# A change to a kernel

A Trainium2 kernel in raw Bass for eight cores. Each change is traced through the code before it is run; then its result is given, and at the end why.

## The inputs

From the reference program:

~~~python
D_MODEL = 1024
BATCH = 16
SEQ = 2048
DEPTH = 2
N_A_LAYERS = DEPTH // 2
N_B_LAYERS = DEPTH - N_A_LAYERS
LRU_WIDTH = 1344
LRU_BLOCKS = 8
LRU_BLOCK_DIM = LRU_WIDTH // LRU_BLOCKS
LRU_CONV_WIDTH = 4
RG_C = 8.0
N_HEADS = 16
N_KV_HEADS = 2
HEAD_DIM = 64
GROUP = N_HEADS // N_KV_HEADS
ROPE_DIM = HEAD_DIM // 4
ROPE_THETA = 500000.0
WINDOW = 128
BLOCK = 128
D_FF = 3 * D_MODEL
FFN_CONV_WIDTH = 3
EPS = 1e-6
MAX_POS_OFFSET = 4096
MASK_VALUE = -1e30
def setup_inputs(seed: int = 0) -> dict:
    key = jax.random.key(seed)
    ks = jax.random.split(key, 32)
    f32 = jnp.float32
    def nrm(k, shape, fan_in):
        return jax.random.normal(k, shape, f32) * (fan_in ** -0.5)
    def gain(k, shape):
        return 1.0 + 0.05 * jax.random.normal(k, shape, f32)
    def bias(k, shape):
        return 0.02 * jax.random.normal(k, shape, f32)
    x = jax.random.normal(ks[0], (BATCH, SEQ, D_MODEL), f32)
    offsets = jax.random.randint(ks[1], (BATCH, 1), 0, MAX_POS_OFFSET, dtype=jnp.int32)
    positions = (offsets + jnp.arange(SEQ, dtype=jnp.int32)[None, :]).astype(jnp.int32)
    u = jax.random.uniform(ks[2], (N_A_LAYERS, LRU_WIDTH), f32, minval=0.9, maxval=0.999)
    s_a = u ** (1.0 / RG_C)
    lam = jnp.log(s_a) - jnp.log1p(-s_a)
    qkv_w = N_HEADS * HEAD_DIM
    kv_w = N_KV_HEADS * HEAD_DIM
    return {
        "x": x,
        "positions": positions,
        "a_norm": gain(ks[3], (N_A_LAYERS, D_MODEL)),
        "a_w_gate": nrm(ks[4], (N_A_LAYERS, D_MODEL, LRU_WIDTH), D_MODEL),
        "a_w_in": nrm(ks[5], (N_A_LAYERS, D_MODEL, LRU_WIDTH), D_MODEL),
        "a_conv_w": nrm(ks[6], (N_A_LAYERS, LRU_CONV_WIDTH, LRU_WIDTH), LRU_CONV_WIDTH),
        "a_conv_b": bias(ks[7], (N_A_LAYERS, LRU_WIDTH)),
        "a_w_rg": nrm(ks[8], (N_A_LAYERS, LRU_BLOCKS, LRU_BLOCK_DIM, LRU_BLOCK_DIM), LRU_BLOCK_DIM),
        "a_b_rg": bias(ks[9], (N_A_LAYERS, LRU_WIDTH)),
        "a_w_ig": nrm(ks[10], (N_A_LAYERS, LRU_BLOCKS, LRU_BLOCK_DIM, LRU_BLOCK_DIM), LRU_BLOCK_DIM),
        "a_b_ig": bias(ks[11], (N_A_LAYERS, LRU_WIDTH)),
        "a_lam": lam,
        "a_w_out": nrm(ks[12], (N_A_LAYERS, LRU_WIDTH, D_MODEL), LRU_WIDTH),
        "kv_norm": gain(ks[13], (D_MODEL,)),
        "w_k": nrm(ks[14], (D_MODEL, kv_w), D_MODEL),
        "w_v": nrm(ks[15], (D_MODEL, kv_w), D_MODEL),
        "k_norm": gain(ks[16], (HEAD_DIM,)),
        "b_norm": gain(ks[17], (N_B_LAYERS, D_MODEL)),
        "b_w_q": nrm(ks[18], (N_B_LAYERS, D_MODEL, qkv_w), D_MODEL),
        "q_norm": gain(ks[19], (N_B_LAYERS, HEAD_DIM)),
        "sinks": 0.5 * jax.random.normal(ks[20], (N_B_LAYERS, N_HEADS), f32),
        "b_w_o": nrm(ks[21], (N_B_LAYERS, qkv_w, D_MODEL), qkv_w),
        "f_norm": gain(ks[22], (DEPTH, D_MODEL)),
        "f_w_up": nrm(ks[23], (DEPTH, D_MODEL, 2 * D_FF), D_MODEL),
        "f_conv_w": nrm(ks[24], (DEPTH, FFN_CONV_WIDTH, 2 * D_FF), FFN_CONV_WIDTH),
        "f_conv_b": bias(ks[25], (DEPTH, 2 * D_FF)),
        "f_w_down": nrm(ks[26], (DEPTH, D_FF, D_MODEL), D_FF),
    }
~~~

## The kernel

This version passes the check below. Parts that the changes do not touch are left out, as marked.

~~~python
import numpy as np
import concourse.bass as bass
import concourse.mybir as mybir
from contextlib import ExitStack
from concourse.bass_utils import run_bass_kernel_spmd
F32 = mybir.dt.float32
BF16 = mybir.dt.bfloat16
I32 = mybir.dt.int32
AF = mybir.ActivationFunctionType
ALU = mybir.AluOpType
NCORES = 8
D = 1024
S = 2048
NSEQ = 2
T = 512
NT = S // T
NB = T // 128
KD = D // 128
LW = 1344
LWP = 1408
NJ = LWP // 128
LBLK = 168
FF = 3072
NPAIR = FF // 128
NH = 16
HD = 64
NCH = KD + 1
EPS = 1e-6
ROPE_DIM = 16
NF = ROPE_DIM // 2
NPC = 128 // NF
ROPE_THETA = 500000.0
TWO_PI = float(2 * np.pi)
NG = 4
NW = 5
TAB_EXP = "natural_log_exp_and_others"
TAB_GELU = "gelu_apprx_tanh_and_others"
def gate_tile_list():
    tiles = []
    for j in range(NJ):
        c0, c1 = j * 128, min(j * 128 + 128, LW)
        b0, b1 = c0 // LBLK, (c1 - 1) // LBLK
        r0, r1 = b0 * LBLK, (b1 + 1) * LBLK
        tiles.append(list(range(r0 // 128, (r1 - 1) // 128 + 1)))
    return tiles
GT = gate_tile_list()
NGT = sum(len(g) for g in GT)
RI_AT = [2 * 128 * 128 * sum(len(g) for g in GT[:j]) for j in range(NJ + 1)]
def attn_jobs(t):
    jobs = []
    for i in range(NB):
        nb = t * NB + i
        kbs = [kb for kb in (nb - 1, nb) if kb >= 0]
        for g in range(2):
            for hg in range(2):
                for n, kb in enumerate(kbs):
                    jobs.append((i, g, hg, n, kb, len(kbs)))
    return jobs
WROWS = {"w_in": 704, "w_gate": 704, "w_ri": 2 * NGT * 8, "w_out": 704, "w_up0": 3072, "w_down0": 1536,
         "w_k": 64, "w_v": 64, "w_q": 512, "w_o": 512, "w_up1": 3072, "w_down1": 1536}
PIECE = {"w_in": 256, "w_gate": 256, "w_ri": 560, "w_out": 352, "w_up0": 512, "w_down0": 384,
         "w_k": 64, "w_v": 64, "w_q": 512, "w_o": 512, "w_up1": 512, "w_down1": 384}
def pieces(n):
    return [(r, min(PIECE[n], WROWS[n] - r)) for r in range(0, WROWS[n], PIECE[n])]
FIRST_CASTS = [("w_in", 0), ("w_in", 1), ("w_gate", 0), ("w_ri", 0), ("w_in", 2), ("w_gate", 1), ("w_gate", 2),
               ("w_out", 0), ("w_out", 1)]
LATER_CASTS = ([("w_up0", 0), ("w_up0", 1), ("w_up0", 2), ("w_up0", 3), ("w_up0", 4), ("w_up0", 5)]
               + [("w_down0", i) for i in range(4)] + [("w_k", 0), ("w_v", 0), ("w_q", 0), ("w_o", 0)]
               + [("w_up1", i) for i in range(6)] + [("w_down1", i) for i in range(4)])
def head_of(light, s, t):
    squares = [("lsq", s, t, light, KD - 1)] if light == "a" else [("lsq", s, t, light, None)]
    norm = [("lnorm", s, t, light)]
    products = [("kxn", s, t), ("lxn", s, t, light)] if light == "a" else [("lxn", s, t, light)]
    return squares, norm, products
# ... lines 75 to 109 left out
    def chain(n):
        return ([("proj", s, t, n)] if n < NCH else []) + ([("ms", s, t, n - 1)] if 0 <= n - 1 < NCH else []) + (
            [("rot", s, t, n - 2)] if 0 <= n - 2 < NCH else [])
# ... lines 113 to 118 left out
    for at, two in zip(steps, jobs):
# ... lines 120 to 125 left out
def jobs_in_twos(t):
    n = len(attn_jobs(t))
    return [(jn, jn + 1) for jn in range(0, n, 2)]
def sums_of(values, t):
    jobs = attn_jobs(t)
    return [("normo",) + u[1:] for u in values if jobs[u[3]][3] == jobs[u[3]][5] - 1]
def merge(a, b):
    out = []
    ia = ib = 0
    while ia < len(a) or ib < len(b):
        if ib >= len(b) or (ia < len(a) and (ia + 1) * len(b) <= (ib + 1) * len(a)):
            out.append(a[ia])
            ia += 1
        else:
            out.append(b[ib])
            ib += 1
    return out
def schedule():
    order = [("xload", 0, 0)] + [("x", 0, 0, blk) for blk in range(NB)] + [("xload", 1, 0)]
    order += [("lsq", 0, 0, "r", None), ("lnorm", 0, 0, "r"), ("lxn", 0, 0, "r")]
    n_slots = 4 * NT * 2 // 2 + 1
    for k in range(n_slots):
        light = ("r" if (k // 2) % 2 == 0 else "a", k % 2, k // 4) if k < n_slots - 1 else None
# ... lines 149 to 167 left out
        for step in range(32):
# ... lines 169 to 183 left out
                order += plan.get(step + 0.5, [])
            if ffn and l == 0 and step > NPAIR:
                order.append(("lsq", s, t, "a", step - NPAIR - 1))
            if k == 0 and step % 3 == 2:
                order.append(("cast", 1))
            if k in (1, 2) and step % 4 == 1:
                order.append(("cast", 1))
        if k == 2:
            order.append(("cast", len(LATER_CASTS)))
        head = []
        nxt = None
        if k + 1 < n_slots - 1:
# ... lines 196 to 229 left out
                n_sq += 1
            body = out
        order += body
    return order
def build_program():
    nc = bass.Bass("TRN2", target_bir_lowering=False)
    es = ExitStack()
    order = schedule()
    def dram_in(name, shape, dt=F32):
        return nc.dram_tensor(name, list(shape), dt, kind="ExternalInput").ap()
    def dram_tmp(name, shape, dt):
        return nc.dram_tensor(name, list(shape), dt, kind="Internal").ap()
    x_d = dram_in("x", [NSEQ, S, D])
    pos_d = dram_in("pos", [NSEQ, S], I32)
    y_d = nc.dram_tensor("y", [NSEQ, S, D], F32, kind="ExternalOutput").ap()
    wf = {n: dram_in(n, [r, 2048]) for n, r in WROWS.items()}
    wb = {n: dram_tmp(n + "_b", [r, 2048], BF16).rearrange("r c -> (r c)") for n, r in WROWS.items()}
# ... lines 247 to 253 left out
    identf_d = dram_in("ident_f", [128, 128])
    cmat_d = dram_in("cmat", [128, 3 * 128])
    invf_d = dram_in("invf", [128, 1])
    ARENA = 53200 * 4
    arena_t = es.enter_context(nc.sbuf_tensor("arena", [128, ARENA // 4], F32))
    base = nc.sbuf_base - ARENA
    place = {"at": base}
    def buf(name, shape, dtype):
        size = int(np.prod(shape)) * (4 if dtype in (F32, I32) else 2)
        tensor = nc.alloc_sbuf_tensor_at(name, [128] + list(shape), dtype, offset=place["at"])
        place["at"] += (size + 31) // 32 * 32
        assert place["at"] <= base + ARENA, name
        return tensor[:]
    h = [buf(f"h{s}", [KD, T], F32) for s in range(NSEQ)]
    identf = buf("identf", [128], F32)
    cmat = buf("cmat_s", [3, 128], BF16)
# ... lines 270 to 290 left out
    wup_s = [buf(f"wup{i}", [KD, 2, 128], BF16) for i in range(3)]
    wd_s = [buf(f"wd{i}", [NPAIR, 128], BF16) for i in range(2)]
    f_xn = buf("fxn", [KD, T], BF16)
    f_rstd = buf("frstd", [T], F32)
    at = place["at"]
    f_sq = buf("fsq", [KD, T], BF16)
    PC = NSEQ * S // NPC
# ... lines 298 to 306 left out
    at = place["at"]
# ... lines 308 to 310 left out
    lw = [buf(f"lw{i}", [NJ * 128], BF16) for i in range(NW)]
    l_xn = buf("lxn", [KD, T], BF16)
    l_rstd = buf("lrstd", [T], F32)
    yo = [buf(f"yo{i}", [2, 512], F32) for i in range(2)]
    Ct = buf("Ct", [T], BF16)
    St = buf("St", [T], F32)
    one = place["at"]
# ... lines 318 to 325 left out
    end = place["at"]
# ... lines 327 to 337 left out
    p_s = [buf(f"pT{i}", [T], BF16) for i in range(4)]
    assert place["at"] <= end
    place["at"] = end
    psum_t = es.enter_context(nc.psum_tensor("psum", [128, 8 * 512], F32))
    ps = [psum_t[:, b * 512:(b + 1) * 512] for b in range(8)]
    def semaphore(name):
        return es.enter_context(nc.semaphore(name))
    bank_full = [semaphore(f"bank_full{b}") for b in range(8)]
    bank_free = [semaphore(f"bank_free{b}") for b in range(8)]
    const_in = semaphore("const_in")
    cmat_in = semaphore("cmat_in")
    cst_set = semaphore("cst_set")
    rder_step = semaphore("rder_step")
    rder_act = semaphore("rder_act")
    sk_set = semaphore("sk_set")
    skb_set = semaphore("skb_set")
    cast_done = {(n, i): semaphore(f"cast_{n}_{i}") for n in WROWS for i in range(len(pieces(n)))}
    xin_in = [semaphore(f"xin_in{i}") for i in range(NB)]
    yo_out = [semaphore(f"yo_out{i}") for i in range(2)]
    lsq_full = semaphore("lsq_full")
    fsq_full = semaphore("fsq_full")
    lrstd_full = semaphore("lrstd_full")
    frstd_full = semaphore("frstd_full")
    lxn_full = semaphore("lxn_full")
    kxn_full = semaphore("kxn_full")
    fxn_full = semaphore("fxn_full")
    rstd_ln = semaphore("rstd_ln")
    lw_in = [semaphore(f"lw_in{i}") for i in range(NW)]
    acc_full = semaphore("acc_full")
    rtail_full = semaphore("rtail_full")
    rhalo_step = semaphore("rhalo_step")
    conv_step = semaphore("conv_step")
    xr_full = semaphore("xr_full")
    tuh_full = semaphore("tuh_full")
    a_full = semaphore("a_full")
    a2_full = semaphore("a2_full")
    sqrt_full = semaphore("sqrt_full")
    u_full = semaphore("u_full")
    y_full = semaphore("y_full")
    state_full = semaphore("state_full")
    ob_full = semaphore("ob_full")
    wup_in = [semaphore(f"wup_in{i}") for i in range(3)]
    wd_in = [semaphore(f"wd_in{i}") for i in range(2)]
    facc_full = semaphore("facc_full")
    ftail_full = semaphore("ftail_full")
    fhalo_step = semaphore("fhalo_step")
    tap_full = semaphore("tap_full")
    halo_full = semaphore("halo_full")
    gelu_full = semaphore("gelu_full")
    actb_full = semaphore("actb_full")
    posi_in = semaphore("posi_in")
    rope_step = semaphore("rope_step")
    sin_full = semaphore("sin_full")
    rope_out = semaphore("rope_out")
    rope_set = semaphore("rope_set")
    rope_in = semaphore("rope_in")
    qsq_full = semaphore("qsq_full")
    rq_ln = semaphore("rq_ln")
    rq_full = semaphore("rq_full")
    head_step = semaphore("head_step")
    rot_full = semaphore("rot_full")
    prob_full = semaphore("prob_full")
    mask_full = semaphore("mask_full")
    pt_free = semaphore("pt_free")
    rec_ln = semaphore("rec_ln")
    rec_full = semaphore("rec_full")
    def cw(j, i):
        return recc[:, j, i:i + 1]
    N_CONST = 7
    nth, kinds = {}, {}
    for u in order:
        nth[u] = kinds.get(u[0], 0)
# ... lines 410 to 421 left out
        elif u[0] in ("lnorm", "fnorm"):
# ... lines 423 to 428 left out
    def before(kind, u):
        i = where[u]
        while i > 0:
            i -= 1
            if order[i][0] == kind:
                return order[i]
        return None
    where = {u: i for i, u in enumerate(order)}
    lw_list, lw_no = [], {}
    for u in order:
        need = []
        if u[0] == "rin":
            need = [("w_in", u[3] * 128 * 1024, 1024)]
        elif u[0] == "rgate":
            need = [("w_gate", u[3] * 128 * 1024, 1024), ("w_ri", RI_AT[u[3]], 256 * len(GT[u[3]]))]
        elif u[0] == "rout":
            need = [("w_out", u[3] * 128 * NJ * 128, NJ * 128)]
        elif u[0] == "proj":
            need = [("w_k", 0, 1024)] if u[3] == 0 else [("w_q", (u[3] - 1) * 128 * 1024, 1024)]
        elif u[0] == "vproj":
            need = [("w_v", 0, 1024)]
        elif u[0] == "oproj":
            need = [("w_o", u[3] * 128 * 1024, 1024)]
        for i, (n, first, cols) in enumerate(need):
            lw_no[(u, i)] = len(lw_list)
            lw_list.append((u, i, n, first, cols))
    bank_of = {}
    bank_uses = [0] * 8
    def tensor_program(pe):
        pe.wait_ge(const_in, 16 * N_CONST)
        pe.wait_ge(cmat_in, 16)
        ring = {"n": 0}
        def take(b, key):
            n = bank_uses[b]
            bank_uses[b] = n + 1
            bank_of[key] = (b, n + 1)
            if n > 0:
                pe.wait_ge(bank_free[b], n)
            return ps[b]
        def light_bank():
            ring["n"] += 1
            return 4 + (ring["n"] - 1) % 4
        def light_weight(u, i):
            n = lw_no[(u, i)]
            pe.wait_ge(lw_in[n % NW], 16 * (n // NW + 1))
            return lw[n % NW].rearrange("p (a b) -> p a b", b=128)
        for u in order:
            kind = u[0]
            if kind == "x":
                _, s, t, blk = u
                pe.wait_ge(xin_in[blk], 16 * (nth[u] // NB + 1))
                for half in range(2):
                    b = light_bank()
# ... lines 482 to 527 left out
            elif kind == "rgate":
# ... lines 529 to 535 left out
                w = light_weight(u, 1)
                pe.wait_ge(xr_full, NJ * (nth[("rin", s, t, 0)] // NJ) + max(GT[j]) + 1)
                for half, key in enumerate(("rg", "ig")):
                    b = light_bank()
# ... lines 540 to 554 left out
            elif kind == "up":
                _, s, l, t, c = u
                n = nth[u]
                w = wup_s[n % 3]
                pe.wait_ge(wup_in[n % 3], 16 * (n // 3 + 1))
                for g in range(2):
                    b = 2 * (c % 2) + g
                    bk = take(b, u + (g,))
# ... lines 563 to 567 left out
            elif kind in ("down0", "down"):
                _, s, l, t, m = u
                n = nth[u]
                b = m % 4
                if kind == "down0":
                    take(b, ("down", s, l, t, m))
                    pe.wait_ge(wd_in[n % 2], 16 * (n // 2 + 1))
                for k in range(NPAIR // 2) if kind == "down0" else range(NPAIR // 2, NPAIR):
                    if m == 0:
                        pe.wait_ge(actb_full, gelu_no[(s, l, t, k)] + 1)
# ... lines 578 to 602 left out
            elif kind == "ms":
                _, s, t, n = u
                bk = take(6, u)
                pe.wait_ge(qsq_full, nth[("proj", s, t, n)] + 1)
                pe.matmul(bk, bones_bf, head_s[n % 5]["qsq"], start=True, stop=True).then_inc(bank_full[6])
            elif kind == "rot":
# ... lines 609 to 665 left out
    def scalar_program(act):
        now = {"table": ""}
        def table(name):
            if now["table"] != name:
                act.preload_act_table_set(name)
                now["table"] = name
# ... lines 672 to 679 left out
        def rstd_of(u, rstd, full, n_used, used):
            b, n = bank_of[u]
            table(TAB_EXP)
            if n_used:
                act.wait_ge(used, n_used)
            act.wait_ge(bank_full[b], n)
            act.activation(out=rstd, in_=ps[b], func=AF.Ln, bias=CE, scale=1.0 / D).then_inc(bank_free[b])
            act.wait_ge(bank_free[b], n)
            act.activation(out=rstd, in_=rstd, func=AF.Exp, scale=-0.5).then_inc(full)
        n_rec = 0
        for u in order:
            kind = u[0]
            if kind == "xload":
# ... lines 693 to 699 left out
                for blk in range(NB):
                    act.dma_start(out=xin[blk], in_=x_d[s, t * T + blk * 128:t * T + (blk + 1) * 128, :]).then_inc(xin_in[blk], 16)
            elif kind == "x":
                _, s, t, blk = u
# ... lines 704 to 707 left out
            elif kind == "o":
                _, s, t, blk = u
                b, n = bank_of[u + (0,)]
                act.wait_ge(bank_full[b], n)
                if nth[u] >= 2:
                    act.wait_ge(yo_out[blk % 2], 16 * (nth[u] // 2))
                act.activation(out=yo[blk % 2][:, 0, :], in_=ps[b], func=AF.Copy).then_inc(bank_free[b])
            elif kind == "store":
                _, s, t, blk = u
                for half in range(2):
# ... lines 718 to 847 left out
            elif kind == "ms":
# ... lines 849 to 851 left out
                table(TAB_EXP)
                act.wait_ge(bank_full[b], nn)
                act.activation(out=rq, in_=ps[b], func=AF.Ln, bias=CE, scale=1.0 / HD).then_inc(bank_free[b])
                act.wait_ge(bank_free[b], nn)
                act.activation(out=rq, in_=rq, func=AF.Exp, scale=-0.5).then_inc(rq_full)
            elif kind == "prob":
# ... lines 858 to 879 left out
    def vector_program(dve):
        for col, val in ((0, EPS), (1, 0.25), (2, 1.0), (3, -float(np.pi))):
            dve.memset(cst[:, col:col + 1], val).then_inc(cst_set)
        dve.wait_ge(const_in, 16 * N_CONST)
        dve.wait_ge(rder_act, 2)
        for i, (in0, mul) in enumerate(((tmpc, -4.0), (recc[:, :, 5], 0.5), (recc[:, :, 6], 0.5))):
            dve.tensor_scalar(out=rder[:, i, :], in0=in0, scalar1=mul, scalar2=None, op0=ALU.mult,
# ... lines 887 to 890 left out
        def add_to_h(u, s, m):
            b, n = bank_of[u]
            dve.wait_ge(bank_full[b], n)
            dve.tensor_tensor(out=h[s][:, m, :], in0=ps[b], in1=h[s][:, m, :], op=ALU.add).then_inc(bank_free[b])
        def normalise(s, gi, xn, rstd, full):
            for k in range(KD):
                dve.scalar_tensor_tensor(out=xn[:, k, :], in0=h[s][:, k, :], scalar=gains[:, gi, k:k + 1], in1=rstd,
                                         op0=ALU.mult, op1=ALU.mult).then_inc(full)
        for u in order:
# ... lines 900 to 906 left out
            elif kind == "o":
                _, s, t, blk = u
                b, n = bank_of[u + (1,)]
                dve.wait_ge(bank_full[b], n)
                if nth[u] >= 2:
                    dve.wait_ge(yo_out[blk % 2], 16 * (nth[u] // 2))
                dve.tensor_copy(out=yo[blk % 2][:, 1, :], in_=ps[b]).then_inc(bank_free[b])
            elif kind == "kxn":
                _, s, t = u
                dve.wait_ge(lrstd_full, nth[("lnorm", s, t, "a")] + 1)
# ... lines 917 to 932 left out
            elif kind == "fxn":
                _, s, l, t = u
                dve.wait_ge(frstd_full, nth[("fnorm", s, l, t)] + 1)
                last = before("up", u)
                if last is not None:
# ... lines 938 to 940 left out
            elif kind == "rin":
# ... lines 942 to 947 left out
                for i in range(2):
                    dve.scalar_tensor_tensor(out=acc[:, 1 + i:T], in0=bk[:, 0:T - 1 - i], scalar=cw(j, 2 - i),
                                             in1=acc[:, 1 + i:T], op0=ALU.mult, op1=ALU.add).then_inc(conv_step)
                    n_cv += 1
                    dve.wait_ge(conv_step, n_cv)
# ... lines 953 to 997 left out
            elif kind == "ropecalc":
# ... lines 999 to 1005 left out
                for i, off in enumerate((0.5, 0.75)):
# ... lines 1007 to 1021 left out
                    dve.wait_ge(rope_step, n_rope)
                    dve.scalar_tensor_tensor(out=zz, in0=zz, scalar=0.0, in1=zz, op0=ALU.is_lt, op1=ALU.add).then_inc(rope_step)
                    n_rope += 1
            elif kind == "ms":
# ... lines 1026 to 1029 left out
                dve.wait_ge(rq_full, nth[u] + 1)
                dve.wait_ge(qsq_full, nth[("proj", s, t, n)] + 1)
                dve.scalar_tensor_tensor(out=hs["qnb"], in0=ps[b], scalar=gain, in1=hs["rq"], op0=ALU.mult,
                                         op1=ALU.mult).then_inc(bank_free[b])
            elif kind == "rot":
# ... lines 1035 to 1037 left out
                if n == 0:
                    dve.wait_ge(rope_in, 128 * (nth[("rope", s, t)] + 1))
                dve.wait_ge(bank_full[b], nn)
                dve.tensor_tensor(out=hs["qsq"], in0=ps[b], in1=St, op=ALU.mult).then_inc(bank_free[b])
                dve.tensor_tensor(out=hs["qnb"], in0=hs["qnb"], in1=Ct, op=ALU.mult).then_inc(head_step)
                n_hs += 1
                dve.wait_ge(bank_free[b], nn)
                dve.wait_ge(head_step, n_hs)
                out = Kf[s][t % 2] if n == 0 else qrot[:, n - 1, :]
                dve.tensor_tensor(out=out, in0=hs["qnb"], in1=hs["qsq"], op=ALU.add).then_inc(rot_full)
            elif kind == "normo":
                _, s, t, jn = u
# ... lines 1050 to 1056 left out
                                  in0=ps[b][:, 0:256].rearrange("p (a b) -> p a b", a=2),
                                  in1=rec.rearrange("p (a b) -> p a b", a=2), op=ALU.mult).then_inc(bank_free[b])
    def gpsimd_program(pool):
        def cast(n, i):
            r, rr = pieces(n)[i]
            dst = wb[n].rearrange("(r c) -> r c", c=2048)[r:r + rr, :].rearrange("(a b) c -> b a c", b=4)
            src = wf[n][r:r + rr, :].rearrange("(a b) c -> b a c", b=4)
            pool.dma_start(out=dst, in_=src).then_inc(cast_done[(n, i)], 16)
        pool.dma_start(out=cmat, in_=cmat_d.rearrange("p (a b) -> p a b", a=3)).then_inc(cmat_in, 16)
        pool.wait_ge(const_in, 16 * N_CONST)
        for blk in range(NB):
            pool.wait_ge(xin_in[blk], 16)
        for n, i in FIRST_CASTS:
            cast(n, i)
        n_cast = n_rh = n_fh = 0
        for u in order:
            kind = u[0]
            if kind == "ropecalc":
                pool.memset(Ct, 1.0).then_inc(rope_set)
                pool.memset(St, 0.0).then_inc(rope_set)
            if kind == "cast":
                for _ in range(u[1]):
                    if n_cast < len(LATER_CASTS):
                        cast(*LATER_CASTS[n_cast])
                        n_cast += 1
            elif kind == "rhalo":
                _, s, t = u
                pool.wait_ge(rtail_full, nth[("rin", s, t - 1, NJ - 1)] + 1)
                last = before("rin", u)
                pool.wait_ge(xr_full, nth[last] + 1)
                tl = tails_r[s]
                def tap(out, x, w):
                    pool.tensor_tensor(out=out, in0=tl[:, :, x], in1=recc[:, :, w], op=ALU.mult).then_inc(rhalo_step)
# ... lines 1090 to 1096 left out
                for out, add in ((0, 0), (1, 1), (0, 2)):
                    pool.wait_ge(rhalo_step, n_rh)
                    pool.tensor_tensor(out=hal_r[:, :, out], in0=hal_r[:, :, out], in1=hal_t[:, :, add],
                                       op=ALU.add).then_inc(rhalo_step)
                    n_rh += 1
            elif kind == "rexp":
# ... lines 1103 to 1110 left out
            elif kind == "rsqrt":
                _, s, t, grp = u
                for j in grp:
                    n = exp_no[(s, t, j)]
                    pool.wait_ge(sqrt_full, n + 1)
                    pool.wait_ge(tuh_full, nth[("rgate", s, t, j)] + 1)
                    pool.tensor_tensor(out=tu_s[j % NG], in0=tu_s[j % NG], in1=s2_s[j % NG], op=ALU.mult).then_inc(u_full)
            elif kind == "rscan":
# ... lines 1119 to 1123 left out
            elif kind == "fhalo":
                _, s, l, t = u
                pool.wait_ge(ftail_full, 2 * nth[("up", s, l, t - 1, NPAIR - 1)] + 2)
                T0, T1 = tails_f[s][l][:, :, 0], tails_f[s][l][:, :, 1]
                pool.tensor_tensor(out=hal[:, :, 1], in0=T1, in1=ffnc[:, l, :, 0], op=ALU.mult).then_inc(fhalo_step)
                pool.tensor_tensor(out=hal[:, :, 0], in0=T1, in1=ffnc[:, l, :, 1], op=ALU.mult).then_inc(fhalo_step)
                pool.tensor_tensor(out=hal2, in0=T0, in1=ffnc[:, l, :, 0], op=ALU.mult).then_inc(fhalo_step)
                n_fh += 3
                pool.wait_ge(fhalo_step, n_fh)
                pool.tensor_tensor(out=hal[:, :, 0], in0=hal[:, :, 0], in1=hal2, op=ALU.add).then_inc(fhalo_step)
                n_fh += 1
                pool.wait_ge(fhalo_step, n_fh)
            elif kind == "up":
                _, s, l, t, c = u
                if t > 0:
                    acc = agv[nth[u] % 4]
                    pool.wait_ge(tap_full, 2 * nth[u] + 2)
                    pool.tensor_tensor(out=acc[:, :, 0:2], in0=acc[:, :, 0:2], in1=hal[:, c:48:NPAIR, :],
                                       op=ALU.add).then_inc(halo_full)
            elif kind == "gelu":
                _, s, l, t, cs = u
                for c in cs:
                    up = ("up", s, l, t, c)
                    acc = agv[nth[up] % 4]
                    pool.wait_ge(gelu_full, gelu_no[(s, l, t, c)] + 1)
                    b, n = bank_of[up + (1,)]
                    pool.wait_ge(bank_free[b], n)
                    if t > 0:
                        pool.wait_ge(halo_full, halo_no[up] + 1)
                    pool.tensor_tensor(out=actb[:, c, :], in0=acc[:, 0, :], in1=acc[:, 1, :], op=ALU.mult).then_inc(actb_full)
            elif kind == "prob":
# ... lines 1155 to 1165 left out
    def sync_program(sp):
        for dst, src in ((identf, identf_d), (gains, gains_d.rearrange("p (a b) -> p a b", a=5)),
                         (recc, recc_d.rearrange("p (a b) -> p a b", a=NJ)),
                         (ffnc, ffnc_d.rearrange("p (a b c) -> p a b c", a=2, b=48)), (qkg, qkg_d), (invf, invf_d),
                         (sk[0:1, :], sinks_d)):
            sp.dma_start(out=dst, in_=src).then_inc(const_in, 16)
        for f in range(NF):
            sp.dma_start(out=posi[f * NPC:(f + 1) * NPC, :],
                         in_=pos_d.rearrange("s (c i) -> (s c) i", i=PC)).then_inc(posi_in, 16)
        cast_seen = {}
        def weight(n, first, cols):
            r1 = (first + 128 * cols - 1) // 2048
            for i, (r, rr) in enumerate(pieces(n)):
                if r <= r1 and (n, i) not in cast_seen:
                    cast_seen[(n, i)] = 1
                    sp.wait_ge(cast_done[(n, i)], 16)
            return wb[n][first:first + 128 * cols].rearrange("(p f) -> p f", p=128)
        for u in order:
            kind = u[0]
            if kind == "rgate" and nth[u] == 0:
                sp.wait_ge(sin_full, 2)
                sp.dma_start(out=sin_d.rearrange("f (c i) -> (f c) i", i=PC), in_=sin_s).then_inc(rope_out, 16)
                sp.dma_start(out=cos_d.rearrange("f (c i) -> (f c) i", i=PC), in_=cos_s).then_inc(rope_out, 16)
            if kind in ("rin", "rgate", "rout", "proj", "vproj", "oproj"):
                i = 0
                while (u, i) in lw_no:
                    n = lw_no[(u, i)]
                    _, _, name, first, cols = lw_list[n]
                    if n >= NW:
                        old, oi = lw_list[n - NW][:2]
                        key = old
                        if old[0] == "rgate":
                            key = old + ("gate" if oi == 0 else "ig",)
                        b, nn = bank_of[key]
                        sp.wait_ge(bank_full[b], nn)
                    sp.dma_start(out=lw[n % NW][:, 0:cols], in_=weight(name, first, cols)).then_inc(lw_in[n % NW], 16)
                    i += 1
            elif kind == "up":
                _, s, l, t, c = u
                n = nth[u]
                if n >= 3:
                    b, nn = bank_of[up_order[n - 3] + (1,)]
                    sp.wait_ge(bank_full[b], nn)
                sp.dma_start(out=wup_s[n % 3], in_=weight(f"w_up{l}", c * 128 * 2048, 2048).rearrange(
                    "p (a g b) -> p a g b", a=KD, g=2)).then_inc(wup_in[n % 3], 16)
            elif kind == "down0":
                _, s, l, t, m = u
                n = nth[u]
                if n >= 2:
                    b, nn = bank_of[down_order[n - 2]]
                    sp.wait_ge(bank_full[b], nn)
                sp.dma_start(out=wd_s[n % 2], in_=weight(f"w_down{l}", m * 128 * NPAIR * 128, NPAIR * 128).rearrange(
                    "p (a b) -> p a b", a=NPAIR)).then_inc(wd_in[n % 2], 16)
            elif kind == "rope":
                _, s, t = u
                n = nth[u]
                if n == 0:
                    sp.wait_ge(rope_set, 2)
                    sp.wait_ge(rope_out, 32)
                else:
                    last = before("rot", u)
                    sp.wait_ge(rot_full, nth[last] + 1)
                at = s * S + t * T
                for row in (0, NF, 64, 64 + NF):
                    sp.dma_start(out=Ct[row:row + NF, :], in_=cos_d[:, at:at + T]).then_inc(rope_in, 16)
                    sp.dma_start(out=St[row:row + NF, :], in_=sin_d[:, at:at + T]).then_inc(rope_in, 16)
        for i in range(2):
            sp.wait_ge(yo_out[i], 16 * (NSEQ * NT * NB // 2))
    up_order = [u for u in order if u[0] == "up"]
    down_order = [u for u in order if u[0] == "down"]
# ... lines 1236 to 1248 left out
def _img(w, kc):
    K, N = w.shape
    assert K == kc * 128
    return np.ascontiguousarray(w.reshape(kc, 128, N).transpose(1, 0, 2).reshape(128, kc * N))
def prepare_shared(inp):
# ... lines 1254 to 1256 left out
    w_in = np.pad(np.asarray(inp["a_w_in"][0], f), ((0, 0), (0, pad)))
    w_gate = np.pad(np.asarray(inp["a_w_gate"][0], f), ((0, 0), (0, pad)))
    def chunked_cols(w):
        return np.ascontiguousarray(w.reshape(KD, 128, NJ, 128).transpose(2, 1, 0, 3).reshape(NJ, 128, KD * 128))
# ... lines 1261 to 1263 left out
    for key in ("a_w_rg", "a_w_ig"):
        wbd = np.zeros((LWP, LWP), f)
        blk = np.asarray(inp[key][0], f)
# ... lines 1267 to 1271 left out
    o["w_ri"] = np.concatenate([tile.reshape(-1) for tile in tiles])
    w_out = np.pad(np.asarray(inp["a_w_out"][0], f), ((0, pad), (0, 0)))
# ... lines 1274 to 1290 left out
    def vimg(v, kc):
        return np.asarray(v, f).reshape(kc, 128).T
# ... lines 1293 to 1295 left out
    def padv(v):
        return np.pad(np.asarray(v, f), (0, pad))
# ... lines 1298 to 1311 left out
    o["qk_g"] = np.ascontiguousarray(np.stack([np.tile(qn, 2), np.tile(kn, 2)], 1))
# ... lines 1313 to 1318 left out
    R = np.zeros((128, 128), f)
# ... lines 1320 to 1330 left out
_CACHE = {}
# ... lines 1332 to 1348 left out
~~~

## The check

Each version is built for the chip and then run in the instruction-level simulator with its race detector on. The run must end, and the outputs must be finite and agree with the reference within bounds. A version can fail by a data race, a semaphore race, a deadlock, NaN or inf, wrong values, a read of memory that it has not written, or a refusal by the build. The simulator fills memory that was never written with NaN and refuses most reads of bytes that still belong to an earlier tile.

## Change 1, to the kernel above

~~~diff
--- before.py
+++ after.py
@@ -58,15 +58,46 @@
     return jobs
 WROWS = {"w_in": 704, "w_gate": 704, "w_ri": 2 * NGT * 8, "w_out": 704, "w_up0": 3072, "w_down0": 1536,
          "w_k": 64, "w_v": 64, "w_q": 512, "w_o": 512, "w_up1": 3072, "w_down1": 1536}
-PIECE = {"w_in": 256, "w_gate": 256, "w_ri": 560, "w_out": 352, "w_up0": 512, "w_down0": 384,
-         "w_k": 64, "w_v": 64, "w_q": 512, "w_o": 512, "w_up1": 512, "w_down1": 384}
-def pieces(n):
-    return [(r, min(PIECE[n], WROWS[n] - r)) for r in range(0, WROWS[n], PIECE[n])]
-FIRST_CASTS = [("w_in", 0), ("w_in", 1), ("w_gate", 0), ("w_ri", 0), ("w_in", 2), ("w_gate", 1), ("w_gate", 2),
-               ("w_out", 0), ("w_out", 1)]
-LATER_CASTS = ([("w_up0", 0), ("w_up0", 1), ("w_up0", 2), ("w_up0", 3), ("w_up0", 4), ("w_up0", 5)]
-               + [("w_down0", i) for i in range(4)] + [("w_k", 0), ("w_v", 0), ("w_q", 0), ("w_o", 0)]
-               + [("w_up1", i) for i in range(6)] + [("w_down1", i) for i in range(4)])
+NSTAGE = 3
+def light_tiles(u):
+    if u[0] == "rin":
+        return [("w_in", u[3] * 128 * 1024, 1024)]
+    if u[0] == "rgate":
+        return [("w_gate", u[3] * 128 * 1024, 1024), ("w_ri", RI_AT[u[3]], 256 * len(GT[u[3]]))]
+    if u[0] == "rout":
+        return [("w_out", u[3] * 128 * NJ * 128, NJ * 128)]
+    if u[0] == "proj":
+        return [("w_k", 0, 1024)] if u[3] == 0 else [("w_q", (u[3] - 1) * 128 * 1024, 1024)]
+    if u[0] == "vproj":
+        return [("w_v", 0, 1024)]
+    if u[0] == "oproj":
+        return [("w_o", u[3] * 128 * 1024, 1024)]
+    return []
+def with_casts(order):
+    ahead = {}
+    uses = []
+    for u in order:
+        for i in range(len(light_tiles(u))):
+            uses.append((u, i))
+    for n, (u, i) in enumerate(uses):
+        if u[1:3] == (0, 0):
+            at = uses[n - 3][0] if n >= 3 else order[0]
+            ahead.setdefault(at, []).append(("wc", "light", u, i))
+    for l in range(2):
+        for c in range(NPAIR):
+            at = ("up", 0, l, 0, c - 2) if c >= 2 else ("fnorm", 0, l, 0)
+            ahead.setdefault(at, []).append(("wc", "up", ("up", 0, l, 0, c), 0))
+        for m in range(KD):
+            for half in range(2):
+                if m < 2:
+                    at = ("up", 0, l, 0, NPAIR - 6 + 2 * m + half)
+                else:
+                    at = ("down0" if half == 0 else "down", 0, l, 0, m - 1)
+                ahead.setdefault(at, []).append(("wc", "down", ("down", 0, l, 0, m), half))
+    out = []
+    for u in order:
+        out += ahead.get(u, []) + [u]
+    return out
 def head_of(light, s, t):
     squares = [("lsq", s, t, light, KD - 1)] if light == "a" else [("lsq", s, t, light, None)]
     norm = [("lnorm", s, t, light)]
@@ -184,12 +215,6 @@
                 order += plan.get(step + 0.5, [])
             if ffn and l == 0 and step > NPAIR:
                 order.append(("lsq", s, t, "a", step - NPAIR - 1))
-            if k == 0 and step % 3 == 2:
-                order.append(("cast", 1))
-            if k in (1, 2) and step % 4 == 1:
-                order.append(("cast", 1))
-        if k == 2:
-            order.append(("cast", len(LATER_CASTS)))
         head = []
         nxt = None
         if k + 1 < n_slots - 1:
@@ -230,9 +255,9 @@
                 n_sq += 1
             body = out
         order += body
-    return order
+    return with_casts(order)
 def build_program():
-    nc = bass.Bass("TRN2", target_bir_lowering=False)
+    nc = bass.Bass("TRN2", target_bir_lowering=False, dynamic_dma_scratch_size=1024)
     es = ExitStack()
     order = schedule()
     def dram_in(name, shape, dt=F32):
@@ -254,7 +279,7 @@
     identf_d = dram_in("ident_f", [128, 128])
     cmat_d = dram_in("cmat", [128, 3 * 128])
     invf_d = dram_in("invf", [128, 1])
-    ARENA = 53200 * 4
+    ARENA = 57040 * 4
     arena_t = es.enter_context(nc.sbuf_tensor("arena", [128, ARENA // 4], F32))
     base = nc.sbuf_base - ARENA
     place = {"at": base}
@@ -311,6 +336,7 @@
     lw = [buf(f"lw{i}", [NJ * 128], BF16) for i in range(NW)]
     l_xn = buf("lxn", [KD, T], BF16)
     l_rstd = buf("lrstd", [T], F32)
+    yo_at = place["at"]
     yo = [buf(f"yo{i}", [2, 512], F32) for i in range(2)]
     Ct = buf("Ct", [T], BF16)
     St = buf("St", [T], F32)
@@ -338,6 +364,13 @@
     p_s = [buf(f"pT{i}", [T], BF16) for i in range(4)]
     assert place["at"] <= end
     place["at"] = end
+    stage = [buf(f"stage{i}", [2048], F32) for i in range(NSTAGE - 1)]
+    place["at"] = yo_at
+    stage.append(buf(f"stage{NSTAGE - 1}", [2048], F32))
+    assert place["at"] <= yo_at + 2 * 2 * 512 * 4
+    place["at"] = one
+    cmatf = buf("cmatf", [3, 128], F32)
+    place["at"] = end
     psum_t = es.enter_context(nc.psum_tensor("psum", [128, 8 * 512], F32))
     ps = [psum_t[:, b * 512:(b + 1) * 512] for b in range(8)]
     def semaphore(name):
@@ -346,12 +379,17 @@
     bank_free = [semaphore(f"bank_free{b}") for b in range(8)]
     const_in = semaphore("const_in")
     cmat_in = semaphore("cmat_in")
+    cmat_set = semaphore("cmat_set")
     cst_set = semaphore("cst_set")
     rder_step = semaphore("rder_step")
     rder_act = semaphore("rder_act")
     sk_set = semaphore("sk_set")
     skb_set = semaphore("skb_set")
-    cast_done = {(n, i): semaphore(f"cast_{n}_{i}") for n in WROWS for i in range(len(pieces(n)))}
+    stage_in = [semaphore(f"stage_in{i}") for i in range(NSTAGE)]
+    w_cast = semaphore("w_cast")
+    lw_out = [semaphore(f"lw_out{i}") for i in range(NW)]
+    wup_out = [semaphore(f"wup_out{i}") for i in range(3)]
+    wd_out = [semaphore(f"wd_out{i}") for i in range(2)]
     xin_in = [semaphore(f"xin_in{i}") for i in range(NB)]
     yo_out = [semaphore(f"yo_out{i}") for i in range(2)]
     lsq_full = semaphore("lsq_full")
@@ -436,27 +474,51 @@
     where = {u: i for i, u in enumerate(order)}
     lw_list, lw_no = [], {}
     for u in order:
-        need = []
-        if u[0] == "rin":
-            need = [("w_in", u[3] * 128 * 1024, 1024)]
-        elif u[0] == "rgate":
-            need = [("w_gate", u[3] * 128 * 1024, 1024), ("w_ri", RI_AT[u[3]], 256 * len(GT[u[3]]))]
-        elif u[0] == "rout":
-            need = [("w_out", u[3] * 128 * NJ * 128, NJ * 128)]
-        elif u[0] == "proj":
-            need = [("w_k", 0, 1024)] if u[3] == 0 else [("w_q", (u[3] - 1) * 128 * 1024, 1024)]
-        elif u[0] == "vproj":
-            need = [("w_v", 0, 1024)]
-        elif u[0] == "oproj":
-            need = [("w_o", u[3] * 128 * 1024, 1024)]
-        for i, (n, first, cols) in enumerate(need):
+        for i, (n, first, cols) in enumerate(light_tiles(u)):
             lw_no[(u, i)] = len(lw_list)
             lw_list.append((u, i, n, first, cols))
+    wc_list = [u for u in order if u[0] == "wc"]
+    wc_no = {(u[2], u[3]): n for n, u in enumerate(wc_list)}
+    loads_of, stores_of, src_cast = {}, {}, {}
+    def lay_out(ring_tiles, ring, size, halves):
+        n_load, n_store = [0] * size, [0] * size
+        for n, key in enumerate(ring_tiles):
+            if (key[0], 0) in wc_no if halves == 2 else key in wc_no:
+                n_store[n % size] += halves
+                src_cast[(ring, n)] = wc_no[(key[0], 1) if halves == 2 else key]
+            else:
+                n_load[n % size] += 1
+            loads_of[(ring, n)], stores_of[(ring, n)] = n_load[n % size], n_store[n % size]
+    lay_out([t[:2] for t in lw_list], "light", NW, 1)
+    lay_out([(u, 0) for u in order if u[0] == "up"], "up", 3, 1)
+    lay_out([(u, 0) for u in order if u[0] == "down"], "down", 2, 2)
+    def tile_of(u):
+        _, ring, v, i = u
+        if ring == "light":
+            n = lw_no[(v, i)]
+            _, _, name, first, cols = lw_list[n]
+            return ring, n, lw[n % NW][:, 0:cols], lw_out[n % NW], name, first, cols, 0, cols
+        n = nth[v]
+        _, _, l, _, c = v
+        if ring == "up":
+            return ring, n, wup_s[n % 3].rearrange("p a g b -> p (a g b)"), wup_out[n % 3], f"w_up{l}", c * 128 * 2048, 2048, 0, 2048
+        half = NPAIR * 64
+        return (ring, n, wd_s[n % 2].rearrange("p a b -> p (a b)")[:, i * half:(i + 1) * half], wd_out[n % 2], f"w_down{l}",
+                c * 128 * NPAIR * 128, NPAIR * 128, i * half, half)
+    def user_before(ring, n):
+        if ring == "light":
+            if n < NW:
+                return None
+            old, oi = lw_list[n - NW][:2]
+            return old + ("gate" if oi == 0 else "ig",) if old[0] == "rgate" else old
+        if ring == "up":
+            return up_order[n - 3] + (1,) if n >= 3 else None
+        return down_order[n - 2] if n >= 2 else None
     bank_of = {}
     bank_uses = [0] * 8
     def tensor_program(pe):
         pe.wait_ge(const_in, 16 * N_CONST)
-        pe.wait_ge(cmat_in, 16)
+        pe.wait_ge(cmat_set, 1)
         ring = {"n": 0}
         def take(b, key):
             n = bank_uses[b]
@@ -470,7 +532,10 @@
             return 4 + (ring["n"] - 1) % 4
         def light_weight(u, i):
             n = lw_no[(u, i)]
-            pe.wait_ge(lw_in[n % NW], 16 * (n // NW + 1))
+            if ("light", n) in src_cast:
+                pe.wait_ge(w_cast, src_cast[("light", n)] + 1)
+            else:
+                pe.wait_ge(lw_in[n % NW], 16 * loads_of[("light", n)])
             return lw[n % NW].rearrange("p (a b) -> p a b", b=128)
         for u in order:
             kind = u[0]
@@ -556,7 +621,10 @@
                 _, s, l, t, c = u
                 n = nth[u]
                 w = wup_s[n % 3]
-                pe.wait_ge(wup_in[n % 3], 16 * (n // 3 + 1))
+                if ("up", n) in src_cast:
+                    pe.wait_ge(w_cast, src_cast[("up", n)] + 1)
+                else:
+                    pe.wait_ge(wup_in[n % 3], 16 * loads_of[("up", n)])
                 for g in range(2):
                     b = 2 * (c % 2) + g
                     bk = take(b, u + (g,))
@@ -571,7 +639,10 @@
                 b = m % 4
                 if kind == "down0":
                     take(b, ("down", s, l, t, m))
-                    pe.wait_ge(wd_in[n % 2], 16 * (n // 2 + 1))
+                    if ("down", n) in src_cast:
+                        pe.wait_ge(w_cast, src_cast[("down", n)] + 1)
+                    else:
+                        pe.wait_ge(wd_in[n % 2], 16 * loads_of[("down", n)])
                 for k in range(NPAIR // 2) if kind == "down0" else range(NPAIR // 2, NPAIR):
                     if m == 0:
                         pe.wait_ge(actb_full, gelu_no[(s, l, t, k)] + 1)
@@ -711,6 +782,8 @@
                 act.wait_ge(bank_full[b], n)
                 if nth[u] >= 2:
                     act.wait_ge(yo_out[blk % 2], 16 * (nth[u] // 2))
+                else:
+                    act.wait_ge(w_cast, len(wc_list))
                 act.activation(out=yo[blk % 2][:, 0, :], in_=ps[b], func=AF.Copy).then_inc(bank_free[b])
             elif kind == "store":
                 _, s, t, blk = u
@@ -880,6 +953,8 @@
     def vector_program(dve):
         for col, val in ((0, EPS), (1, 0.25), (2, 1.0), (3, -float(np.pi))):
             dve.memset(cst[:, col:col + 1], val).then_inc(cst_set)
+        dve.wait_ge(cmat_in, 16)
+        dve.tensor_copy(out=cmat, in_=cmatf).then_inc(cmat_set)
         dve.wait_ge(const_in, 16 * N_CONST)
         dve.wait_ge(rder_act, 2)
         for i, (in0, mul) in enumerate(((tmpc, -4.0), (recc[:, :, 5], 0.5), (recc[:, :, 6], 0.5))):
@@ -910,6 +985,8 @@
                 dve.wait_ge(bank_full[b], n)
                 if nth[u] >= 2:
                     dve.wait_ge(yo_out[blk % 2], 16 * (nth[u] // 2))
+                else:
+                    dve.wait_ge(w_cast, len(wc_list))
                 dve.tensor_copy(out=yo[blk % 2][:, 1, :], in_=ps[b]).then_inc(bank_free[b])
             elif kind == "kxn":
                 _, s, t = u
@@ -1057,28 +1134,24 @@
                                   in0=ps[b][:, 0:256].rearrange("p (a b) -> p a b", a=2),
                                   in1=rec.rearrange("p (a b) -> p a b", a=2), op=ALU.mult).then_inc(bank_free[b])
     def gpsimd_program(pool):
-        def cast(n, i):
-            r, rr = pieces(n)[i]
-            dst = wb[n].rearrange("(r c) -> r c", c=2048)[r:r + rr, :].rearrange("(a b) c -> b a c", b=4)
-            src = wf[n][r:r + rr, :].rearrange("(a b) c -> b a c", b=4)
-            pool.dma_start(out=dst, in_=src).then_inc(cast_done[(n, i)], 16)
-        pool.dma_start(out=cmat, in_=cmat_d.rearrange("p (a b) -> p a b", a=3)).then_inc(cmat_in, 16)
-        pool.wait_ge(const_in, 16 * N_CONST)
-        for blk in range(NB):
-            pool.wait_ge(xin_in[blk], 16)
-        for n, i in FIRST_CASTS:
-            cast(n, i)
-        n_cast = n_rh = n_fh = 0
+        n_rh = n_fh = 0
         for u in order:
             kind = u[0]
             if kind == "ropecalc":
                 pool.memset(Ct, 1.0).then_inc(rope_set)
                 pool.memset(St, 0.0).then_inc(rope_set)
-            if kind == "cast":
-                for _ in range(u[1]):
-                    if n_cast < len(LATER_CASTS):
-                        cast(*LATER_CASTS[n_cast])
-                        n_cast += 1
+            elif kind == "wc":
+                k = nth[u]
+                ring, n, dst, out_sem, _, _, _, at, cols = tile_of(u)
+                pool.wait_ge(stage_in[k % NSTAGE], 16 * (k // NSTAGE + 1))
+                old = user_before(ring, n)
+                if old is not None:
+                    b, nn = bank_of[old]
+                    pool.wait_ge(bank_full[b], nn)
+                stored = stores_of[(ring, n)] - (2 if ring == "down" else 1)
+                if stored:
+                    pool.wait_ge(out_sem, 16 * stored)
+                pool.tensor_copy(out=dst, in_=stage[k % NSTAGE][:, 0:cols]).then_inc(w_cast)
             elif kind == "rhalo":
                 _, s, t = u
                 pool.wait_ge(rtail_full, nth[("rin", s, t - 1, NJ - 1)] + 1)
@@ -1142,6 +1215,8 @@
                                        op=ALU.add).then_inc(halo_full)
             elif kind == "gelu":
                 _, s, l, t, cs = u
+                if nth[u] == 0:
+                    pool.wait_ge(rope_out, 32)
                 for c in cs:
                     up = ("up", s, l, t, c)
                     acc = agv[nth[up] % 4]
@@ -1169,19 +1244,49 @@
                          (ffnc, ffnc_d.rearrange("p (a b c) -> p a b c", a=2, b=48)), (qkg, qkg_d), (invf, invf_d),
                          (sk[0:1, :], sinks_d)):
             sp.dma_start(out=dst, in_=src).then_inc(const_in, 16)
+        sp.dma_start(out=cmatf, in_=cmat_d.rearrange("p (a b) -> p a b", a=3)).then_inc(cmat_in, 16)
         for f in range(NF):
             sp.dma_start(out=posi[f * NPC:(f + 1) * NPC, :],
                          in_=pos_d.rearrange("s (c i) -> (s c) i", i=PC)).then_inc(posi_in, 16)
-        cast_seen = {}
-        def weight(n, first, cols):
-            r1 = (first + 128 * cols - 1) // 2048
-            for i, (r, rr) in enumerate(pieces(n)):
-                if r <= r1 and (n, i) not in cast_seen:
-                    cast_seen[(n, i)] = 1
-                    sp.wait_ge(cast_done[(n, i)], 16)
-            return wb[n][first:first + 128 * cols].rearrange("(p f) -> p f", p=128)
+        at_store = {"n": 0}
+        def rows_of(w, first, cols):
+            return w[first:first + 128 * cols].rearrange("(p f) -> p f", p=128)
+        def store_casts(upto):
+            while at_store["n"] <= upto:
+                k = at_store["n"]
+                _, _, src, out_sem, name, first, cols, at, part = tile_of(wc_list[k])
+                sp.wait_ge(w_cast, k + 1)
+                sp.dma_start(out=rows_of(wb[name], first, cols)[:, at:at + part], in_=src).then_inc(out_sem, 16)
+                at_store["n"] = k + 1
+        stored_at = {}
+        for k, u in enumerate(wc_list):
+            ring, n, _, out_sem, name, first = tile_of(u)[:6]
+            stored_at[(name, first)] = (k, out_sem, stores_of[(ring, n)])
+        seen = set()
+        def weight(ring, n, name, first, cols, out_sem):
+            k, sem, count = stored_at[(name, first)]
+            store_casts(k)
+            if (name, first) not in seen:
+                seen.add((name, first))
+                sp.wait_ge(sem, 16 * count)
+            old = user_before(ring, n)
+            if old is not None:
+                b, nn = bank_of[old]
+                sp.wait_ge(bank_full[b], nn)
+            if stores_of[(ring, n)]:
+                sp.wait_ge(out_sem, 16 * stores_of[(ring, n)])
+            return rows_of(wb[name], first, cols)
         for u in order:
             kind = u[0]
+            if kind == "wc":
+                k = nth[u]
+                _, _, _, _, name, first, cols, at, part = tile_of(u)
+                if k >= NSTAGE:
+                    sp.wait_ge(w_cast, k - NSTAGE + 1)
+                src = rows_of(wf[name].rearrange("r c -> (r c)"), first, cols)[:, at:at + part]
+                sp.dma_start(out=stage[k % NSTAGE][:, 0:part], in_=src).then_inc(stage_in[k % NSTAGE], 16)
+                if k >= NSTAGE:
+                    store_casts(k - NSTAGE)
             if kind == "rgate" and nth[u] == 0:
                 sp.wait_ge(sin_full, 2)
                 sp.dma_start(out=sin_d.rearrange("f (c i) -> (f c) i", i=PC), in_=sin_s).then_inc(rope_out, 16)
@@ -1191,31 +1296,22 @@
                 while (u, i) in lw_no:
                     n = lw_no[(u, i)]
                     _, _, name, first, cols = lw_list[n]
-                    if n >= NW:
-                        old, oi = lw_list[n - NW][:2]
-                        key = old
-                        if old[0] == "rgate":
-                            key = old + ("gate" if oi == 0 else "ig",)
-                        b, nn = bank_of[key]
-                        sp.wait_ge(bank_full[b], nn)
-                    sp.dma_start(out=lw[n % NW][:, 0:cols], in_=weight(name, first, cols)).then_inc(lw_in[n % NW], 16)
+                    if ("light", n) not in src_cast:
+                        src = weight("light", n, name, first, cols, lw_out[n % NW])
+                        sp.dma_start(out=lw[n % NW][:, 0:cols], in_=src).then_inc(lw_in[n % NW], 16)
                     i += 1
             elif kind == "up":
                 _, s, l, t, c = u
                 n = nth[u]
-                if n >= 3:
-                    b, nn = bank_of[up_order[n - 3] + (1,)]
-                    sp.wait_ge(bank_full[b], nn)
-                sp.dma_start(out=wup_s[n % 3], in_=weight(f"w_up{l}", c * 128 * 2048, 2048).rearrange(
-                    "p (a g b) -> p a g b", a=KD, g=2)).then_inc(wup_in[n % 3], 16)
+                if ("up", n) not in src_cast:
+                    src = weight("up", n, f"w_up{l}", c * 128 * 2048, 2048, wup_out[n % 3])
+                    sp.dma_start(out=wup_s[n % 3].rearrange("p a g b -> p (a g b)"), in_=src).then_inc(wup_in[n % 3], 16)
             elif kind == "down0":
                 _, s, l, t, m = u
                 n = nth[u]
-                if n >= 2:
-                    b, nn = bank_of[down_order[n - 2]]
-                    sp.wait_ge(bank_full[b], nn)
-                sp.dma_start(out=wd_s[n % 2], in_=weight(f"w_down{l}", m * 128 * NPAIR * 128, NPAIR * 128).rearrange(
-                    "p (a b) -> p a b", a=NPAIR)).then_inc(wd_in[n % 2], 16)
+                if ("down", n) not in src_cast:
+                    src = weight("down", n, f"w_down{l}", m * 128 * NPAIR * 128, NPAIR * 128, wd_out[n % 2])
+                    sp.dma_start(out=wd_s[n % 2].rearrange("p a b -> p (a b)"), in_=src).then_inc(wd_in[n % 2], 16)
             elif kind == "rope":
                 _, s, t = u
                 n = nth[u]
~~~

### Trace

1. The diff, in order.
 - `PIECE`, `pieces` and both cast lists go. `light_tiles` and `with_casts` insert `("wc", ring, unit, half)` units into the order; `schedule` drops its `cast` units and returns `with_casts(order)`.
 - DMA scratch is 1024; `ARENA` grows to 57040*4. Three F32 stages of 2048 arrive (two after `end`, one over `yo`), and `cmatf` at `one`.
 - `cast_done` goes; `cmat_set`, `stage_in`, `w_cast`, `lw_out`, `wup_out`, `wd_out` come.
 - `lay_out`, `tile_of` and `user_before` number loads and stores per slot.
 - PE waits on `w_cast` for cast tiles, else on counted loads. ACT and DVE `o` wait for all casts. DVE casts `cmatf` to `cmat`.
 - Pool copies stage to weight slot and adds a `rope_out` wait at the first `gelu`.
 - SP loads stages, stores cast tiles to `wb` through `store_casts`, and loads later tiles through `weight`.

2. Space. The arena is 228160 bytes; the Trainium skill's SBUF page gives 224 KiB (229376) per partition. Less 1024 of scratch, about 228,200 remain, so little is spare. The earlier 212800 against 229376 - 16384, about 208 KiB, also left little. Whether the buffers fit inside the arena rests partly on left-out sizes. Stage 2 takes 8192 bytes at `yo_at`, and `yo` spans 2*2*512*4 = 8192, so its assert holds.

3. Operands. Are casts left on a hardware-generated DMA? `wf` to `stage` is F32 to F32, slot to `wb` is BF16 to BF16, `cmat_d` to `cmatf` is F32. The casts are Pool and DVE `tensor_copy` in SBUF. Legal.

4. `cmatf`. DVE waits `cmat_in` 16, copies, increments `cmat_set`; PE waits `cmat_set` before anything. What else lies at `one` is left out. Consumers of PE results there come after that wait; nothing printed contradicts it.

5. Stage reuse. SP's load k waits `w_cast` k - 2, the completion of cast k - 3, which read that stage. At k = 0, 1, 2 no wait; k = 3 waits 1. `stage_in[k % 3]` reaches 16*(k//3+1). The `yo` overlay: the first two `o` units wait `w_cast >= len(wc_list)` on both engines, so stage 2 has been read before `yo` is written. Closed.

6. Pool's slot reuse. Before cast k, Pool waits `bank_full` of the old user and `out_sem` for earlier stores. Is the needed store issued by SP by then? SP at wc k runs `store_casts(k - 3)`. Up ring, consecutive casts: tile c - 3 is cast at most k - 3. Down ring: half 0 of m needs tile m - 2, casts k - 4 and k - 3. Half 1 subtracts 2 as well, so both halves wait for the same earlier count. Light casts are stored by a distance of five tiles, or in an earlier slot of the schedule. Closed.

7. PE's waits. Pool's `w_cast` increments follow wc order, `src_cast` for down takes half 1, the later half. `lw_in`, `wup_in` and `wd_in` counts follow `lay_out`. A second load in a slot waits `bank_full` of its user, so no two loads of one semaphore are in flight. Closed.

8. `gelu` first unit waits `rope_out` 32, which SP issues at the first `rgate`, in the first schedule slot; the first FFN is a slot later. No cycle seen.

9. `weight` on SP. It calls `store_casts(k)` for the cast index of the tile being loaded, then waits `out_sem` for `16 * stores_of[(ring, n)]`, the stores of the slot's earlier occupants. Can the slot's last occupant have a later cast index than the tile loaded, and not be issued yet? Only SP issues stores, at wc k up to k - 3 and here up to the tile's own index.

10. The first half of that question: which casts come last. `n_slots` is 17 with `light` = r or a by `(k // 2) % 2`, sequence `k % 2`, time `k // 4`. Light tile casts exist only for s = 0, t = 0, thus for tiles used in slots 0 and 2. The FFN of a light stage follows one slot later (16 light slots plus one): s0 l0 in slot 1, s1 l0 in 2, s0 l1 in 3, s1 l1 in 4. This placement is inferred, since part of `schedule` is left out. So the final casts are those of l = 1, with K = `len(wc_list)`: down m = 6 half 0 is K - 4, m = 6 half 1 is K - 3, m = 7 halves are K - 2 and K - 1. They are placed ahead of `down0` 5, `down` 5, `down0` 6, `down` 6.

11. At the last wc, k = K - 1, SP runs `store_casts(K - 4)`. Stores K - 3, K - 2 and K - 1 stay unissued, with no later wc unit to push them.

12. The l = 0 transition. Down 6 and 7 of s0 l0 also lag, but the casts of `w_k`, `w_v`, `w_q` and `w_o` follow, far more than three. Those push the stores out before s1's down at the end of the FFN. No stall there.

13. The l = 1 transition. In `down_order`, s1 l1 t0 m = 0 is n = 24, ring slot 0. `weight("down", 24, ...)` runs `store_casts` with the index of s0 l1 m = 0 half 1, below K - 4: nothing is issued. Its `seen` wait is for that tile's own earlier stores, which are out. `bank_full` of `down_order[22]` (s0 l1 m = 6) is met in time.

14. Then `sp.wait_ge(out_sem, 16 * stores_of[("down", 24)])`. Slot 0 stores: l0 m = 0, 2, 4, 6 give 8; l1 the same four give 8; total 16, target 256. m = 6 half 1 (K - 3) has not been issued, so `wd_out[0]` stops at 240.

15. Could another SP line issue it first? Light loads of slots 3 and 4 and the up loads of s1 l1 call `store_casts` with indices already stored. The call reaching K - 3 is the load of m = 6 for s1 l1, behind the wait in SP's program order. `sync_program` is printed whole and has no other caller. SP waits for a store that only SP can issue.

16. Consequence. PE never gets `wd_in[0]` for that tile, `h[1]` is not finished, and the other engines stall. No timing changes the count.

17. Weighing. The stage over `yo` and the slot reuse are closed by `w_cast` and `out_sem`; space and operands raise nothing certain. The 240 against 256 wait is certain on every schedule given the slot order inferred in step 10. The forecast is a hang of SP at the first second-sequence `w_down1` load.

Verdict before the run: it deadlocks (chance of passing: 5 in 100).

### Result

The version deadlocked.

~~~text
DeadlockException: Deadlock detected!
simulate(): machine quiescent with 5 timeline(s) still parked — deadlock:
  Core 0: SP waits for an instruction of its own.
  Core 0: SP is stuck at I-39129 (EventSemaphore, just before kernel.py:1301): lw_out0 (Sem128) is 128 and must be >= 144. SP I-39146 (DMACopy, kernel.py:1259) would add 16, but comes 17 instructions after this wait, on the same engine; 3 more instructions would add to it.
  Core 0: PE is stuck at I-803 (EventSemaphore, just before kernel.py:591): lw_in0 (Sem152) is 0 and must be >= 16. SP I-39130 (DMACopy, kernel.py:1301) would add 16, but comes 1 instruction after I-39129, where SP is stuck; 82 more instructions would add to it.
  Core 0: ACT is stuck at I-20798 (EventSemaphore, just before kernel.py:838): bank_full6 (Sem106) is 18 and must be >= 19. PE I-812 (Matmult, kernel.py:591) would add 1, but comes 9 instructions after I-803, where PE is stuck; 281 more instructions would add to it.
  Core 0: PL is stuck at I-35179 (EventSemaphore, just before kernel.py:1154): stage_in1 (Sem125) is 224 and must be >= 240. SP I-39144 (DMACopy, kernel.py:1287) would add 16, but comes 15 instructions after I-39129, where SP is stuck; 31 more instructions would add to it.
  Core 0: DVE is stuck at I-28863 (EventSemaphore, just before kernel.py:1026): rtail_full (Sem158) is 15 and must be >= 16. ACT I-20800 (Activation, kernel.py:841) would add 1, but comes 2 instructions after I-20798, where ACT is stuck; 72 more instructions would add to it.
~~~

## Trying a fix

The wait is step 9's, but it stops SP at a light load, which step 12 cleared. `lw_out0` is 128 and needs 144. PE's `lw_in0` is 0, so this is slot 0's first load. The first 41 light tiles (11 `rin`, 22 `rgate`, 8 `rout`) are cast, nine of them in slot 0, the last being tile 40; the load is tile 45. Pool's 240 on `stage_in1` is cast 43, so SP has handled `wc` 42 and stored only to cast 39. `weight` calls `store_casts(k)` for the loaded tile's own cast, then waits `16 * stores_of[(ring, n)]`, which includes store 40, later in SP's own program. A repair must issue the slot's last cast store before that wait. Doing so in `weight` also mends steps 13 to 15's 240 against 256 and covers the up ring.

~~~diff
--- before.py
+++ after.py
@@ -480,7 +480,7 @@
     wc_list = [u for u in order if u[0] == "wc"]
     wc_no = {(u[2], u[3]): n for n, u in enumerate(wc_list)}
-    loads_of, stores_of, src_cast = {}, {}, {}
+    loads_of, stores_of, src_cast, last_cast = {}, {}, {}, {}
     def lay_out(ring_tiles, ring, size, halves):
-        n_load, n_store = [0] * size, [0] * size
+        n_load, n_store, last = [0] * size, [0] * size, [-1] * size
         for n, key in enumerate(ring_tiles):
             if (key[0], 0) in wc_no if halves == 2 else key in wc_no:
@@ -490,4 +490,6 @@
                 n_load[n % size] += 1
             loads_of[(ring, n)], stores_of[(ring, n)] = n_load[n % size], n_store[n % size]
+            last[n % size] = src_cast.get((ring, n), last[n % size])
+            last_cast[(ring, n)] = last[n % size]
     lay_out([t[:2] for t in lw_list], "light", NW, 1)
     lay_out([(u, 0) for u in order if u[0] == "up"], "up", 3, 1)
@@ -1275,4 +1277,5 @@
                 sp.wait_ge(bank_full[b], nn)
             if stores_of[(ring, n)]:
+                store_casts(last_cast[(ring, n)])
                 sp.wait_ge(out_sem, 16 * stores_of[(ring, n)])
             return rows_of(wb[name], first, cols)
~~~

`last_cast` names the slot's newest cast, half 1 for the down ring, so every store in the awaited count is issued first. The preceding `bank_full` wait implies that this cast is complete, so the `w_cast` waits inside `store_casts` add no cycle. `at_store` keeps each store single, and neither counts nor space change. The risk is a hidden second fault: Pool's down casts wait for `down` m - 2, and their place among the last `gelu` units rests on left-out schedule lines. Chance of passing: 80 in 100.

The patched version passed the check.

The pass confirms that the added `store_casts` call cures the stall and opens no second one; the patched version was not run on a chip. It keeps the whole change and adds no wait on other engines that `bank_full` does not already imply. "which step 12 cleared": step 12 speaks only of down tiles. Tile 45 and the cast order rest on left-out schedule lines. No run tested the down and up rings alone.

## Why change 1 failed

The rule follows from the code and the message: SP's stream runs in order, so a store that it waits for has to stand ahead of the wait. Before the change SP issued no weight stores: the casts were Pool's DMAs, and SP waited for `cast_done` and `bank_full`. A chip would hang too (not run); the Trainium skill's hang page lists unsatisfiable semaphore waits as a cause.

The trace in hindsight. The mechanism in step 9 is right and decided the forecast, but it was followed only in the down ring; the run stops earlier, in the light ring.

Step 16, "PE never gets `wd_in[0]` for that tile": PE is stuck on `lw_in0`. Step 17, "a hang of SP at the first second-sequence `w_down1` load": the load is the first one into light slot 0, and the counts are not step 14's.

Step 15 considered light loads of "slots 3 and 4" and never slot 1. Steps 10 to 13 rest partly on left-out `schedule` lines. The down stall was never reached in the failing version; in the patched version the added `store_casts` call serves that ring too.

To carry over. Where one queue issues stores lazily and also waits for them, check for every ring, above all at the hand-over from casting to loading, that every store which the wait counts precedes it in that queue's program order.
